# A change to a kernel

A Trainium2 kernel in raw Bass. Each change is traced through the code before it is run; then its result is given, and at the end why.

## The inputs

From the reference program:

~~~python
D_MODEL = 1024
BATCH = 1
SEQ = 1024
DEPTH = 1
CHUNK = 64
Q_BLOCK = 128
RET_HEADS = 4
RET_DK = 128
RET_DV = 256
RET_QK = RET_HEADS * RET_DK
RET_V = RET_HEADS * RET_DV
FOX_HEADS = 8
FOX_DH = 128
FOX_W = FOX_HEADS * FOX_DH
D_FF = (((8 * D_MODEL + 2) // 3 + 255) // 256) * 256
ROPE_THETA = 10000.0
EPS = 1e-6
SPLIT = (RET_QK, RET_QK, RET_V, RET_V, FOX_W, FOX_W, FOX_W, FOX_HEADS, D_MODEL, D_MODEL)
D_IN = 2 * RET_QK + 2 * RET_V + 3 * FOX_W + FOX_HEADS + 2 * D_MODEL
kernel_name = "hybrid_retention_fox_gated_block"
_drawn_inputs = setup_inputs
def setup_inputs(seed: int = 0) -> dict:
    key = jax.random.key(seed)
    ks = jax.random.split(key, 16)
    f32 = jnp.float32
    L, D = DEPTH, D_MODEL
    nrm = lambda k, shape, fan: jax.random.normal(k, shape, f32) * (fan ** -0.5)
    return {
        "x": jax.random.normal(ks[0], (BATCH, SEQ, D), f32),
        "c": jax.random.normal(ks[1], (BATCH, D), f32),
        "ada_w": nrm(ks[2], (L, D, 6 * D), D) * 0.5,
        "ada_b": 0.01 * jax.random.normal(ks[3], (L, 6 * D), f32),
        "norm1_w": 1.0 + 0.01 * jax.random.normal(ks[4], (L, D), f32),
        "w_in": nrm(ks[5], (L, D, D_IN), D),
        "b_f": 1.0 + 3.0 * jax.random.uniform(ks[6], (L, FOX_HEADS), f32),
        "ret_proj": nrm(ks[7], (L, RET_V, D), RET_V),
        "fox_proj": nrm(ks[8], (L, FOX_W, D), FOX_W),
        "w_out": nrm(ks[9], (L, D, D), D),
        "norm2_w": 1.0 + 0.01 * jax.random.normal(ks[10], (L, D), f32),
        "w_gate": nrm(ks[11], (L, D, D_FF), D),
        "w_up": nrm(ks[12], (L, D, D_FF), D),
        "w_down": nrm(ks[13], (L, D_FF, D), D_FF),
        "norm_f_w": 1.0 + 0.01 * jax.random.normal(ks[14], (D,), f32),
    }
def setup_inputs(seed=0):
    import zlib
    import numpy as np
    out = dict(_drawn_inputs(seed))
    spreads = {}
    factors = {'ada_b': 5.68, 'norm1_w': 8.0, 'norm2_w': 8.0, 'norm_f_w': 5.761}
    for name, (base, spread) in spreads.items():
        noise = np.random.default_rng([zlib.crc32(name.encode()), seed]).standard_normal(out[name].shape)
        drawn = base * np.exp(spread * noise) if base else spread * noise
        out[name] = __import__('jax').numpy.asarray(drawn.astype(out[name].dtype))
    for name, factor in factors.items():
        out[name] = (out[name] * factor).astype(out[name].dtype)
    return out
~~~

## The kernel

This version passes the check below. Parts that the changes do not touch are left out, as marked.

~~~python
import concourse.bass as bass
from concourse import mybir
from contextlib import ExitStack
import numpy as np
F32 = mybir.dt.float32
F32R = mybir.dt.float32r
ALU = mybir.AluOpType
ACT = mybir.ActivationFunctionType
P = 128
D = 1024
S = 1024
KT = D // P
TT = S // P
HALF = 512
RH, DK, DV, CHUNK = 4, 128, 256, 64
FH, DH = 8, 128
# ... lines 17 to 22 left out
RET_TILES = 8
T_RET = 0
T_FF = T_RET + RET_TILES * RH
T_FOX = T_FF + 3
FOX_TILES = 4
T_WO = T_FOX + FOX_TILES * (FH - 1) + 2
SLOTS = 4
PAIR_TILES = 6
# ... lines 31 to 33 left out
CHUNKS = [(0, 3), (3, 4), (7, 4)]
RC = P + 4
def host_constants():
    half = DK // 2
# ... lines 38 to 57 left out
def hybrid_block(nc, x, c, ada_w, ada_b, norm1_w, w_in, b_f, ret_proj, fox_proj, w_out, norm2_w,
# ... lines 59 to 76 left out
    with ctx:
        def sb(name, shape, dt=F32, stack=ctx):
            return stack.enter_context(nc.sbuf_tensor("b_" + name, shape, dt))
        def sem(name):
            return ctx.enter_context(nc.semaphore(name))
        def f(ap):
            return ap.bitcast(F32)
        ps = ctx.enter_context(nc.psum_tensor("ps", [P, 8, HALF], F32))
# ... lines 85 to 92 left out
        spare = sb("spare", [P, 1])
        cvec = sb("cvec", [P, KT])
        cact = sb("cact", [P, KT])
        bf = sb("bf", [FH, 1])
# ... lines 97 to 100 left out
        def carve(kb):
            st = ExitStack()
            sb(f"pad{next(pads)}", [P, kb * 256], F32, st)
            return st
        st = ExitStack()
# ... lines 106 to 108 left out
        st.close()
        act_q = [None] * Q7
        for q, kb in enumerate((64, 80, 168, 184, 200, 136, 152)):
            st = carve(kb)
            act_q[q] = sb(f"act_q{q}", [P, 2, KT // 2, HALF], F32R, st)
            st.close()
        st = carve(96)
        quad_t = sb("quad_t", [P, 4, HALF], F32, st)
        st.close()
        st = carve(32)
        f2x = sb("f2x", [P, 2, S], F32R, st)
        st.close()
        st = carve(216)
        nfrow = sb("nfrow", [P, D], F32, st)
        st.close()
        st = carve(96)
        fb = sb("fb", [P, 3, 2, HALF], F32, st)
        snap = sb("snap", [P, 3, HALF], F32, st)
        cb = sb("cb", [P, 3, HALF], F32, st)
        fsum = sb("fsum", [P, 2, HALF], F32, st)
        fu = sb("fu", [P, 3, 2, HALF], F32R, st)
        st.close()
        st = carve(96)
        kept = sb("kept", [P, 20, HALF], F32R, st)
        st.close()
        da, db = [None] * 3, [None] * 3
        for n, (ka, kb) in enumerate(((64, 80), (168, 184), (200, 136))):
            st = carve(ka)
            da[n] = sb(f"da{n}", [P, 4, 2, HALF], F32R, st)
            st.close()
            st = carve(kb)
            db[n] = sb(f"db{n}", [P, 2, 4, HALF], F32R, st)
            st.close()
        dr = [None] * 4
        for n, kb in enumerate((40, 48, 56, 32)):
            st = carve(kb)
            dr[n] = sb(f"dr{n}", [P, 4, HALF], F32, st)
            st.close()
        st = carve(152)
# ... lines 148 to 150 left out
        st = carve(108)
        dn3 = sb("dn3", [P, 4, HALF], F32, st)
        st.close()
        st = ExitStack()
        res2 = sb("res2", [P, TT, D], F32, st)
        st.close()
        st = carve(64)
# ... lines 158 to 160 left out
        hT = sb("hT", [P, 2, KT, S], F32R)
        w_split = sb("w_split", [P, SLOTS, 2, 1024], F32R)
# ... lines 163 to 169 left out
        st = ExitStack()
# ... lines 171 to 175 left out
        st = ExitStack()
# ... lines 177 to 185 left out
        gT = sb("gT", [P, 2, S], F32, st)
        rope = sb("rope", [P, 2, S], F32, st)
        rc = sb("rc", [P, RC], F32, st)
        rss = sb("rss", [P, 4, TT], F32, st)
        st.close()
        vT = vt_ro[:, :].rearrange("p (e s) -> p e s", e=2)
        ro = vt_ro[:, :].rearrange("p (b e) -> p b e", e=DV)
        st = ExitStack()
        fq2 = sb("fq2", [P, 2, S], F32R, st)
        fk2 = sb("fk2", [P, 2, S], F32R, st)
        fv2 = sb("fv2", [P, 2, TT, DH], F32R, st)
        fvT = sb("fvT", [P, S], F32, st)
        probs = sb("probs", [P, TT * (TT + 1) // 2 * P], F32, st)
        pT2 = sb("pT2", [P, 3, 2, HALF], F32R, st)
        fy2 = sb("fy2", [P, 2, S], F32R, st)
        negf = sb("negf", [P, S], F32, st)
        smax = sb("smax", [P, 5, TT], F32, st)
        wd = sb("wd", [P, 2, D], F32, st)
        wd_sum = sb("wd_sum", [P, HALF], F32, st)
        grow2 = sb("grow2", [P, D], F32, st)
        st.close()
        fz = probs[0:FH, 0:3 * S].rearrange("p (a s) -> p a s", a=3)
# ... lines 208 to 214 stand in the diff
        f2 = sb("f2", [P, 2, 2, S], F32R, st)
        ga = sb("ga", [P, 2, HALF], F32, st)
        gb = sb("gb", [P, 2, HALF], F32, st)
        fin = sb("fin", [P, 2, HALF], F32, st)
        mret = sb("mret", [P, 2, S], F32, st)
        grow = sb("grow", [P, D], F32, st)
        st.close()
# ... lines 222 to 224 left out
        w_hi = [sem(f"w_hi{i}") for i in range(SLOTS)]
        w_ready = [sem(f"w_ready{i}") for i in range(SLOTS)]
        w_used = [sem(f"w_used{i}") for i in range(SLOTS)]
# ... lines 228 to 245 left out
        n_tr, n_hi, n_lo = (sem(f"n_{k}") for k in ("tr", "hi", "lo"))
# ... lines 247 to 250 left out
        r_job, r_sw, r_m, r_chain, r_rot, r_hi, r_qk = (
            sem(f"r_{k}") for k in ("job", "sw", "m", "chain", "rot", "hi", "qk"))
        r_v, r_g, r_sc, r_st, r_sthi, r_stlo = (sem(f"r_{k}") for k in ("v", "g", "sc", "st", "sthi", "stlo"))
        r_tr, r_trhi, r_trlo = (sem(f"r_{k}") for k in ("tr", "trhi", "trlo"))
        r_inc, r_state, r_stahi, r_stalo = (sem(f"r_{k}") for k in ("inc", "state", "stahi", "stalo"))
        r_out, r_ro, r_ss, r_ms, r_rt, r_rg, r_ron = (
            sem(f"r_{k}") for k in ("out", "ro", "ss", "ms", "rt", "rg", "ron"))
# ... lines 258 to 263 stand in the diff
            sem(f"a_{k}") for k in ("job", "qkhi", "qk", "v", "tr", "vhi", "vlo"))
        a_nf, a_s, a_t, a_neg, a_e, a_r, a_p = (sem(f"a_{k}") for k in ("nf", "s", "t", "neg", "e", "r", "p"))
        a_pt, a_pthi, a_ptlo, a_pv, a_yhi, a_ylo, a_pj, a_acc = (
            sem(f"a_{k}") for k in ("pt", "pthi", "ptlo", "pv", "yhi", "ylo", "pj", "acc"))
        pair_sems = {k: {n: sem(f"{k}_{n}") for n in (
            "job", "ga", "gm", "gb", "gbm", "f", "hi", "lo", "pj", "acc", "grow")} for k in "o"}
# ... lines 270 to 284 left out
        AFTER_QK = 4 * RH
        h_sum, h_hi, h_lo, x_sum = r_sc, r_st, r_sthi, r_stlo
        AFTER_ST = 2 * RH
# ... lines 288 to 329 left out
        def loaded(c):
            m0, n_m = CHUNKS[c]
# ... lines 332 to 338 left out
        PAIRS = FT // 2
# ... lines 340 to 362 left out
        def down_raw(eng, g):
# ... lines 364 to 374 left out
            m0, n_m = CHUNKS[c]
            eng.dma_start(dr[g % 4][:, 0:n_m], down_units_d[l, m0:m0 + n_m].rearrange("m p c -> p m c")).then_inc(d_raw[g % 4], 16)
        def down_units(eng, c, l):
# ... lines 378 to 382 left out
            m0, n_m = loaded(c)
# ... lines 384 to 400 left out
        def _(sp):
# ... lines 402 to 426 left out
            def load(src, base, j, it=0, per=0, cols=True):
                n = base + j
                slot, turn = slot_turn(base, j - 2, it, per)
                if not isinstance(turn, int) or n >= 2:
                    sp.wait_ge(w_ready[slot], turn + 1)
                dst = w_stage[:, n % 2, :]
                if cols:
                    dst = dst.rearrange("p (k c) -> p k c", c=P)
# ... lines 435 to 468 left out
            def wd_load(m):
                src = wdown[ds(m * 2 * P, 2 * P), :].rearrange("(e p) d -> p e d", p=P)
# ... lines 471 to 473 left out
            def wd_store(m):
                def store(l, made, src):
                    dst = down_rows[ds((m + l * PAIRS) * P, P), :]
# ... lines 477 to 529 left out
            slot, turn = slot_turn(T_WO, 4 + PAIR_TILES * (KT // 2 - 2) + 3)
# ... lines 531 to 578 left out
        def _(pool):
            pool.memset(ada_acc[:, :], 0.0).then_inc(s_azero, 1)
            def split(base, j, it=0, per=0, scaled=False):
                slot, turn = slot_turn(base, j, it, per)
                n = base + j
                src = w_stage[:, n % 2, :]
                hi, lo = w_split[:, slot, 0, :], w_split[:, slot, 1, :]
                pool.wait_ge(w_loaded[n % 2], 16 * (it * (per // 2) + n // 2) + 16)
                if scaled:
                    pool.tensor_tensor(src, src, grow[:, :], ALU.mult).then_inc(w_g, 1)
                return slot, turn, src, hi, lo
            def finish(base, j, part):
                slot, turn, src, hi, lo = part
                if may_follow(turn):
                    pool.wait_ge(w_used[slot], turn)
                pool.tensor_tensor(spare[0:1, :], src[0:1, 0:1], src[0:1, 0:1], ALU.add)
                pool.tensor_scalar(hi, src, 1.0, None, ALU.mult).then_inc(w_hi[slot], 1)
                pool.wait_ge(w_hi[slot], turn + 1)
                pool.tensor_tensor(lo, src, f(hi), ALU.subtract).then_inc(w_ready[slot], 1)
            def tile(base, j, it=0, per=0):
                finish(base, j, split(base, j, it, per))
            def scaled_tile(base, j, count, it=0, per=0):
                part = split(base, j, it, per, scaled=True)
                pool.wait_ge(w_g, count)
# ... lines 603 to 606 left out
            for ch in range(2):
                pool.memset(ada_acc2[:, ch, :], 0.0).then_inc(s_azero, 1)
            for j in range(4, RET_TILES):
                tile(T_RET, j)
# ... lines 611 to 617 stand in the diff
                pool.memset(macc[:, k, :], 0.0).then_inc(s_mzero, 1)
            pool.wait_ge(s_grow2, 16)
            def wd_make(m):
                made = 6 * m
                b11, b12, b21, b22 = wd_block(0, 0), wd_block(0, 1), wd_block(1, 0), wd_block(1, 1)
                pool.wait_ge(wd_in, 16 * m + 16)
                pool.tensor_tensor(wd[:, 0, :], wd[:, 0, :], grow2[:, :], ALU.mult).then_inc(wd_made, 1)
                pool.wait_ge(wd_made, made + 1)
                pool.tensor_tensor(wd_sum[:, :], b12, b11, ALU.subtract).then_inc(wd_made, 1)
                pool.tensor_tensor(wd[:, 1, :], wd[:, 1, :], grow2[:, :], ALU.mult).then_inc(wd_made, 1)
                pool.wait_ge(wd_made, made + 3)
                pool.tensor_tensor(b12, b22, b12, ALU.subtract).then_inc(wd_made, 1)
                pool.wait_ge(wd_out[0], 32 * m + 32)
                pool.tensor_tensor(b11, b22, wd_sum[:, :], ALU.subtract).then_inc(wd_made, 1)
                pool.wait_ge(wd_made, made + 5)
                pool.tensor_tensor(b21, b21, b11, ALU.subtract).then_inc(wd_made, 1)
            with pool.Fori(0, WD_TWICE) as h:
# ... lines 635 to 640 left out
            with pool.Fori(WD_TWICE, FH - 1) as h:
# ... lines 642 to 648 left out
            def pair_splits(base, pairs, sems, scaled_before):
# ... lines 650 to 667 left out
                for half in range(2):
                    pool.wait_ge(sems["ga"], n + half + 1)
                    pool.tensor_tensor(ga[:, half, :], ga[:, half, :], mret[:, 1, half * HALF:(half + 1) * HALF],
                                       ALU.mult).then_inc(sems["gm"], 1)
                part = split(end, 1, scaled=True)
                pool.wait_ge(sems["f"], n)
                for half in range(2):
                    pool.wait_ge(sems["gb"], n + half + 1)
                    pool.tensor_tensor(gb[:, half, :], gb[:, half, :], macc[:, KT - 1, half * HALF:(half + 1) * HALF],
                                       ALU.mult).then_inc(sems["gbm"], 1)
                    pool.wait_ge(sems["gbm"], n + half + 1)
                    pool.wait_ge(sems["gm"], n + half + 1)
                    pool.wait_ge(sems["lo"], n + half - 1)
                    pool.tensor_tensor(fin[:, half, :], ga[:, half, :], gb[:, half, :], ALU.add).then_inc(sems["f"], 1)
# ... lines 682 to 723 left out
        def _(pe):
            def mm(o, l, r, start, stop):
                return pe.matmul(o, l, r, start=start, stop=stop)
# ... lines 727 to 732 left out
            def blk(t):
                return slice(t * P, (t + 1) * P)
            def job_part(bank, place, half, m0, m1):
                for m in range(m0, m1):
                    k, which = m // 3, m % 3
                    w = w_split[:, place[0], int(which == 2), blk(k)]
                    a = hT[:, int(which == 1), k, half * HALF:(half + 1) * HALF]
                    last = mm(ps[:, bank, :], w, a, m == 0, m == 23)
                return last
            def job_end(last, half, place, s):
                last.then_inc(s if half == 0 else w_used[place[0]], 1)
            def job(bank, place, half, s):
                if half == 0:
                    pe.wait_ge(w_ready[place[0]], place[1] + 1)
                job_end(job_part(bank, place, half, 0, 24), half, place, s)
# ... lines 748 to 757 left out
            def first_jobs(places):
                for place in places:
                    pe.wait_ge(w_ready[place[0]], place[1] + 1)
                for half in range(2):
# ... lines 762 to 767 left out
                    for j in range(2):
                        job_end(last[j], half, places[j], r_job)
            pe.wait_ge(s_const, 80)
            pe.wait_ge(s_identr, 3)
            def vectors(n):
                pe.wait_ge(s_aused, (n + 1) * KT)
                for b in range(KT):
                    at = ada_cols(n * KT).start + b * P
                    last = mm(ps[:, n, b:b + 1], ada_acc[:, at:at + P], ones[:, :], True, True)
# ... lines 777 to 781 left out
            def later_vectors():
# ... lines 783 to 786 left out
                for b in range(KT, 3 * KT):
                    mm(ps[:, 0, b:b + 1], ada_acc2[:, b // 16, blk(b % 16)], ones[:, :], True, True)
                for r, at in enumerate((0, D)):
                    for q in range(2):
                        last = mm(ps[0:1, 4 + 2 * r + q, :], ones[:, :],
                                  ada_acc2[:, r, at + q * HALF:at + (q + 1) * HALF], True, True)
                last.then_inc(s_mod, 1)
# ... lines 794 to 800 stand in the diff
                    u = 2 * j + half
                    if u < 2:
                        pe.wait_ge(r_g, h * 4)
                    elif u < 6:
                        pe.wait_ge(r_m, h * 4 + (2 * u - 7 if first else u - 1))
# ... lines 806 to 809 left out
                    job(u % 2, place[j], half, r_job)
                if first:
                    pe.wait_ge(s_modT, 2)
                    first_jobs(place[0:2])
                else:
                    rest_begun(place[0], r_job)
                    ret_job(0, 1)
                for j in (1, 2):
                    if not (first and j == 1):
# ... lines 819 to 837 left out
                for n in range(4):
                    e, q = n // 2, n % 2
                    if n == 0:
                        pe.wait_ge(w_ready[place[4][0]], place[4][1] + 1)
# ... lines 842 to 878 left out
                pe.wait_ge(w_ready[place[5][0]], place[5][1] + 1)
                pe.wait_ge(r_g, h * 4 + 1)
                job_part(0, place[5], 0, 0, 16)
# ... lines 882 to 884 left out
                job_end(job_part(0, place[5], 0, 16, 24), 0, place[5], r_job)
# ... lines 886 to 888 left out
                job_part(1, place[5], 1, 0, 18)
                for u in range(4):
# ... lines 891 to 895 left out
                    for b in range(4):
                        last = pe.transpose(ps[:, 2 + e, blk(b)], ro[:, 4 * q + b, blk(e)], ident)
                    last.then_inc(r_rtr, 1)
                    if u == 1:
                        job_end(job_part(1, place[5], 1, 18, 24), 1, place[5], None)
                if first:
                    later_vectors()
                pe.wait_ge(w_ready[following[0]], following[1] + 1)
# ... lines 904 to 910 stand in the diff
                    q, k = u // KT, u % KT
                    if k == 0:
                        pe.wait_ge(r_ylo, h * 4 + 2 * q + 2)
                    if first and u == 0:
# ... lines 915 to 917 left out
                    for e in range(2):
                        slot = place[6 + e][0]
                        last = product(ps[:, 4 + u % 4, :], pair(w_split[:, slot], blk(k)),
                                       pair(kst[:, e], slice(q * HALF, (q + 1) * HALF)), e == 0, e == 1)
                        if u == 15:
                            last.then_inc(w_used[slot], 1)
# ... lines 924 to 935 stand in the diff
                        pe.wait_ge(g_z, half + 1)
                    else:
                        pe.wait_ge(a_qk, half + 1)
                    job(half, place[j], half, a_job)
            pe.wait_ge(r_ym, 4 * RH)
            pe.wait_ge(r_acc, 16 * RH)
            steps = [(0, s) for s in range(4)] + [(1, s) for s in range(8)]
            def fox_head(base, h, more):
# ... lines 944 to 947 left out
                def v_transposes(q):
                    pe.wait_ge(a_v, h * 2 + q + 1)
                    for b in range(4):
                        last = pe.transpose(ps[:, 6 + q, blk(b)], fvT[:, blk(4 * q + b)], ident)
                    last.then_inc(a_tr, 1)
                p_wo = slot_turn(T_WO, 0)
                def next_part(m0, m1):
                    if not more:
                        for m in range(m0, m1):
                            half, at = m // 24, m % 24
                            if at == 0 and half == 0:
                                pe.wait_ge(w_ready[p_wo[0]], p_wo[1] + 1)
                            if at == 0:
                                pe.wait_ge(a_v, h * 2 + half + 1)
                            last = job_part(half, p_wo, half, at, at + 1)
                            if at == 23:
                                job_end(last, half, p_wo, pair_sems["o"]["job"])
                        return
                    for m in range(m0, m1):
                        j, half, at = m // 48, m // 24 % 2, m % 24
                        if at == 0:
                            if half == 0:
                                pe.wait_ge(w_ready[p_next[j][0]], p_next[j][1] + 1)
# ... lines 971 to 978 left out
                pe.wait_ge(w_ready[p_v[0]], p_v[1] + 1)
# ... lines 980 to 998 left out
                def p_transposes(n):
# ... lines 1000 to 1004 left out
                    for t in range(max(4 * g, s), 4 * g + 4):
                        at = (t * (t + 1) // 2 + s) * P
# ... lines 1007 to 1023 left out
                slot, turn = p_out
# ... lines 1025 to 1039 left out
            def pair_stage(base, pairs, s, bread):
                def first(e, which, i, place):
# ... lines 1042 to 1046 left out
                def second(i, places):
                    def part(u, e):
                        t, q = u // 2, u % 2
                        slot = places[e][0]
# ... lines 1051 to 1185 left out
        def _(act):
            def half_of(buf, half):
                return buf[:, half * HALF:(half + 1) * HALF]
# ... lines 1189 to 1193 left out
            def norm_rows(n, rows, xn, ready=None, scale=True, skip=()):
                for t in range(TT + 2):
# ... lines 1196 to 1203 left out
                    if t >= 2 and scale and t - 2 not in skip:
                        act.wait_ge(n_r, n * TT + t - 1)
                        act.activation(xn[:, t - 2, :], rows[:, t - 2, :], ACT.Copy,
                                       scale=stat[:, 3, t - 2:t - 1]).then_inc(n_xn, 1)
            def norm_hi():
                act.wait_ge(s_amul, 1)
                act.wait_ge(s_modT, 2)
                for u in range(1, 16, 2):
                    k = norm_unit(u)[1]
                    act.wait_ge(n_tr, u + 1)
                    act.activation(turned(u), ps[:, 4 + u % 4, :].rearrange("p (b c) -> p b c", c=P), ACT.Identity,
                                   scale=amul[:, k:k + 1], bias=modT[:, k:k + 1]).then_inc(n_tmp[1], 1)
# ... lines 1216 to 1230 left out
            def ret_head(h, first):
# ... lines 1232 to 1246 left out
                def out_copy(b):
                    act.wait_ge(r_out, h * 8 + b + 1)
                    act.activation(ro[:, b, :], ps[:, 6 + b % 2, 0:DV], ACT.Copy).then_inc(r_ro, 1)
# ... lines 1250 to 1253 left out
                for i, u in enumerate(turn_order(first)):
# ... lines 1255 to 1259 left out
                    act.activation(rsw[P // 2:P, :], ps[0:P // 2, bank, :], ACT.Copy).then_inc(r_sw, 1)
                    act.wait_ge(r_rot, h * 4 + i + 1)
                    dst = rq2[:, 0, :] if j == 0 else kst[:, 0, 0, :]
                    act.activation(half_of(dst, half), rm[:, i % 2, :], ACT.Copy).then_inc(r_hi, 1)
                v_copy(2)
                for q in range(2):
                    act.wait_ge(r_st, h * 2 + q + 1)
                    act.activation(half_of(kst[:, 1, 0], q), rm[:, q, :], ACT.Copy).then_inc(r_sthi, 1)
                v_copy(3)
                for q in range(2):
                    act.wait_ge(r_tr, h * 6 + q + 1)
                    act.activation(kd2[:, 0, 4 * q:4 * q + 4, :],
                                   ps[:, 2 + q, :].rearrange("p (b d) -> p b d", d=P), ACT.Copy,
                                   scale=rc[:, P:P + 1]).then_inc(r_trhi, 1)
                for n in range(4):
                    e, q = n // 2, n % 2
                    act.wait_ge(r_tr, h * 6 + n + 3)
                    act.activation(rv2[:, 0, 4 * q:4 * q + 4, e * P:(e + 1) * P],
                                   ps[:, 2 + q, :].rearrange("p (b d) -> p b d", d=P), ACT.Copy).then_inc(r_trhi, 1)
# ... lines 1279 to 1298 left out
                for u in range(4):
# ... lines 1300 to 1303 left out
                    act.activation(half_of(kst[:, e, 0], q), rm[:, u % 2, :], ACT.Copy).then_inc(r_yhi, 1)
                if first:
# ... lines 1306 to 1309 left out
            ret_head(0, True)
            with act.Fori(0, RH - 1) as i:
                ret_head(i + 1, False)
            act.wait_ge(r_const, 32 + 16 * RH)
            act.wait_ge(r_acc, 16 * RH)
            act.dma_start(ret_merge, macc[:, :, :].rearrange("p k s -> p (k s)")).then_inc(r_spill, 16)
# ... lines 1316 to 1329 stand in the diff
                act.activation(half_of((fq2, fk2)[j][:, 0], half), ps[:, half, :], ACT.Copy,
                               scale=DH ** -0.5 if j == 0 else 1.0).then_inc(a_qkhi, 1)
            for n in range(4):
                qk_hi(n, 0, 1, place[1:])
            act.wait_ge(g_scan, SCANNED)
# ... lines 1335 to 1337 left out
            def fox_head(base, h, more):
# ... lines 1339 to 1341 left out
                def v_copy(half):
                    unit_wait(a_job, h * 3 + 3, half, p_v)
                    act.activation(half_of(fvT, half), ps[:, half, :], ACT.Copy).then_inc(a_v, 1)
                def v_hi(q):
                    act.wait_ge(a_tr, h * 2 + q + 1)
                    act.activation(fv2[:, 0, 4 * q:4 * q + 4, :],
                                   ps[:, 6 + q, :].rearrange("p (b d) -> p b d", d=P), ACT.Copy).then_inc(a_vhi, 1)
                for t in range(TT):
# ... lines 1350 to 1352 left out
                    at = t * (t + 1) // 2 * P
                    p = probs[:, at:at + (t + 1) * P]
# ... lines 1355 to 1360 left out
                def y_hi(g):
                    act.wait_ge(a_pv, h * 12 + (4, 12)[g])
                    act.activation(half_of(fy2[:, 0], g), ps[:, 6 + g, :], ACT.Copy).then_inc(a_yhi, 1)
                for n, (g, s) in enumerate([(0, s) for s in range(4)] + [(1, s) for s in range(8)]):
# ... lines 1365 to 1368 left out
                    act.activation(pT2[:, n % 3, 0, c0:], ps[:, 4 + n % 2, c0:], ACT.Copy).then_inc(a_pthi, 1)
# ... lines 1370 to 1379 left out
            act.wait_ge(a_acc, 16 * FH + 1)
            act.dma_start(grow[:, :], g_rows[0:1, :].partition_broadcast(P)).then_inc(pair_sems["o"]["grow"], 16)
            for e in range(2):
                act.dma_start(mret[:, e, :], ret_merge[:, e * S:(e + 1) * S]).then_inc(o_mret[e], 16)
            act.dma_start(resid[:, :, :], x_v).then_inc(s_xagain, 16)
            def sigmoids(i, e, which, place, s):
                for half in range(2):
                    n = 4 * i + 2 * e + half
                    unit_wait(s["job"], 4 * i + 2 * e + 1 + which, half, place)
                    if which == 0 and n >= 2:
                        act.wait_ge(s["f"], n - 1)
                    act.activation((ga, gb)[which][:, half, :], ps[:, 2 * which + half, :], ACT.Sigmoid).then_inc(
# ... lines 1392 to 1400 left out
            def weight_hi(n):
# ... lines 1402 to 1405 left out
                if u in (0, 3, 6):
                    act.wait_ge(u_raw[p % 2], 32 * (p // 2) + 32)
                    j, e = {0: (0, 0), 3: (0, 1), 6: (1, 1)}[u]
                    src = r[:, j, 4 * e:4 * e + 4, :].rearrange("p k c -> p (k c)")
                elif u in (1, 2):
                    act.wait_ge(u_sum, AFTER_QK + 4 * p + u)
                    src = wsum[:, u - 1, :]
                else:
                    act.wait_ge(u_sum, AFTER_QK + 4 * p + u - 1)
                    src = r[:, 5 - u, 4 * (u - 4):4 * (u - 4) + 4, :].rearrange("p k c -> p (k c)")
# ... lines 1416 to 1419 left out
                elif n >= 8:
                    slot, turn = slot_turn(T_WO, 4 + PAIR_TILES * (KT // 2 - 1) + 1)
                    act.wait_ge(w_used[slot], turn + 1)
                act.activation(wu[:, n % RING, 0, :], src, ACT.Copy).then_inc(u_hi, 1)
            def pair_act(base, pairs, s, body, before):
                first = [slot_turn(base, j) for j in range(4)]
# ... lines 1426 to 1454 left out
            def mod_block(d):
                act.wait_ge(h_tr, AFTER_QK + KT + d + 1)
                act.activation(macc[:, 4:8, d * P:(d + 1) * P], ps[:, 4 + d % 4, :].rearrange("p (b c) -> p b c", c=P),
                               ACT.Identity, scale=amul[:, d:d + 1],
                               bias=modT[:, 3 * KT + d:3 * KT + d + 1]).then_inc(h_mda, 1)
# ... lines 1460 to 1482 left out
            def f_hi(m, l):
# ... lines 1484 to 1491 left out
                if m == LAST:
                    src = (x[:, 0], y[:, 0], fsum[:, 0], fsum[:, 1], x[:, 1], fb[:, 1, 0], y[:, 1])[l]
# ... lines 1494 to 1500 left out
                src = (x[:, 0], y[:, 0], fsum[:, 0], fsum[:, 1], x[:, 1], y[:, 0], y[:, 1])[l]
# ... lines 1502 to 1620 left out
        def _(dve):
            def half_of(buf, half):
                return buf[:, half * HALF:(half + 1) * HALF]
            def tt(o, a, b, op):
                return dve.tensor_tensor(o, a, b, op)
            def lo(dst_lo, value, dst_hi):
# ... lines 1627 to 1685 left out
            def ada_sums(first, units):
                for n in units if first else ():
# ... lines 1688 to 1691 left out
                    if n < early:
                        dve.wait_ge(s_early[n], 16)
                        src = ada_early[n]
                    else:
                        dve.wait_ge(s_aload2[n % 2], 16 * ((n - early) // 2) + 16)
                        src = ada_ring2[:, n % 2, :]
# ... lines 1698 to 1701 left out
            def ret_head(h, first):
# ... lines 1703 to 1747 left out
                for n in range(4):
                    e, q = n // 2, n % 2
                    at = (slice(None), slice(4 * q, 4 * q + 4), slice(e * P, (e + 1) * P))
                    dve.wait_ge(r_trhi, h * 6 + n + 3)
                    lo(rv2[:, 1][at], ps[:, 2 + q, :].rearrange("p (b d) -> p b d", d=P),
                       rv2[:, 0][at]).then_inc(r_trlo, 1)
                def state_step(b):
# ... lines 1755 to 1758 left out
                    else:
                        dve.scalar_tensor_tensor(out=state, in0=state, scalar=rc[:, P + 3:P + 4],
                                                 in1=ps[:, 4 + b % 2, 0:DV], op0=ALU.mult,
                                                 op1=ALU.add).then_inc(r_state, 1)
                    dve.wait_ge(r_stahi, h * 7 + b + 1)
                    lo(state2[:, b % 3, 1, :], state, state2[:, b % 3, 0, :]).then_inc(r_stalo, 1)
# ... lines 1765 to 1768 left out
                dve.tensor_scalar(rss[:, 1, :], rss[:, 0, :], rc[:, P + 2:P + 3], EPS,
                                  ALU.mult, ALU.add).then_inc(r_ms, 1)
# ... lines 1771 to 1773 left out
                dve.tensor_scalar(rss[:, 3, :], rss[:, 3, :], rc[:, P + 1:P + 2], None, ALU.mult).then_inc(r_rg, 1)
                dve.wait_ge(r_rg, h * 2 + 2)
                for q in range(2):
                    o = ro[:, 4 * q:4 * q + 4, :]
                    tt(o, o, rss[:, 3, 4 * q:4 * q + 4].unsqueeze(2).to_broadcast([P, 4, DV]),
                       ALU.mult).then_inc(r_ron, 1)
                ada_sums(first, [14, 15])
                def y_lo(u):
                    q, e = u // 2, u % 2
                    dve.wait_ge(r_yhi, h * 4 + u + 1)
                    lo(half_of(kst[:, e, 1], q), rm[:, u % 2, :], half_of(kst[:, e, 0], q)).then_inc(r_ylo, 1)
                for u in range(4):
# ... lines 1786 to 1792 left out
                    tt(rm[:, u % 2, :], ps[:, 2 + e, :], half_of(gT[:, e], q), ALU.mult).then_inc(r_ym, 1)
# ... lines 1794 to 1796 left out
                if first:
# ... lines 1798 to 1802 left out
                for u in range(16):
# ... lines 1804 to 1806 left out
                    else:
                        dve.wait_ge(w_used[place[7][0]], place[7][1] + 1)
                    o = half_of(macc[:, k], q)
                    if first:
                        if u == 4:
                            dve.wait_ge(s_rowout, 16)
                        dve.tensor_copy(o, ps[:, 4 + u % 4, :]).then_inc(r_acc, 1)
                    else:
                        tt(o, ps[:, 4 + u % 4, :], o, ALU.add).then_inc(r_acc, 1)
# ... lines 1816 to 1849 stand in the diff
                   tots[0][:, 15:47].unsqueeze(2).to_broadcast([FH, 32, 32]), ALU.add).then_inc(g_scan, 1)
            def fox_qk_lo(n, count):
                j, half = n // 2, n % 2
                buf = (fq2, fk2)[j]
                dve.wait_ge(a_qkhi, count)
# ... lines 1855 to 1867 stand in the diff
                def normed(t):
                    at = t * (t + 1) // 2 * P
                    dve.wait_ge(a_e, h * 8 + t + 1)
                    dve.reciprocal(smax[:, 3, t:t + 1], smax[:, 2, t:t + 1]).then_inc(a_r, 1)
                    dve.wait_ge(a_r, h * 8 + t + 1)
                    p = probs[:, at:at + (t + 1) * P]
                    dve.tensor_scalar(p, p, smax[:, 3, t:t + 1], None, ALU.mult).then_inc(a_p, 1)
                def v_lo(q):
                    dve.wait_ge(a_vhi, h * 2 + q + 1)
                    lo(fv2[:, 1, 4 * q:4 * q + 4, :], ps[:, 6 + q, :].rearrange("p (b d) -> p b d", d=P),
# ... lines 1878 to 1880 left out
                for t in range(TT):
                    n, at = (t + 1) * P, t * (t + 1) // 2 * P
                    dve.wait_ge(a_s, h * 8 + t + 1)
                    own = scores[:, t * P:n]
                    tt(own, own, causal_s[:, :], ALU.add).then_inc(a_masked, 1)
                    dve.wait_ge(a_masked, h * 8 + t + 1)
                    dve.tensor_copy(smax[:, 4, t:t + 1], ps[:, 2, 0:1])
                    dve.tensor_tensor_reduce(probs[:, at:at + n], scores[:, :n], negf[:, :n], 1.0, -3.0e38,
                                             ALU.add, ALU.max, smax[:, 0, t:t + 1]).then_inc(a_t, 1)
                    dve.wait_ge(a_t, h * 8 + t + 1)
                    dve.tensor_scalar(smax[:, 1, t:t + 1], smax[:, 0, t:t + 1], -1.0, None,
                                      ALU.mult).then_inc(a_neg, 1)
# ... lines 1893 to 1896 left out
                def y_lo(g):
                    dve.wait_ge(a_yhi, h * 2 + g + 1)
                    lo(half_of(fy2[:, 1], g), ps[:, 6 + g, :], half_of(fy2[:, 0], g)).then_inc(a_ylo, 1)
                for n, (g, s) in enumerate([(0, s) for s in range(4)] + [(1, s) for s in range(8)]):
                    c0 = max(0, s - 4 * g) * P
                    dve.wait_ge(a_pthi, h * 12 + n + 1)
                    lo(pT2[:, n % 3, 1, c0:], ps[:, 4 + n % 2, c0:], pT2[:, n % 3, 0, c0:]).then_inc(a_ptlo, 1)
# ... lines 1904 to 1911 left out
                slot, turn = slot_turn(base, 3 if more else 1, h, FOX_TILES)
                for u in range(16):
# ... lines 1914 to 1918 left out
                    else:
                        dve.wait_ge(w_used[slot], turn + 1)
                    o = half_of(macc[:, k], q)
                    tt(o, ps[:, 2 + u % 4, :], o, ALU.add).then_inc(a_acc, 1)
# ... lines 1923 to 1977 left out
            def pair_dve(base, pairs, s, body, after):
                col = 1 if base == T_WO else 2
                dve.memset(begun[:, col:col + 1], 0.0).then_inc(s["acc"], 1)
                first = [slot_turn(base, j) for j in range(4)]
# ... lines 1982 to 2064 left out
            def f_lo(m, l):
# ... lines 2066 to 2069 left out
                if m == LAST:
                    src = (x[:, 0], y[:, 0], fsum[:, 0], fsum[:, 1], x[:, 1], fb[:, 1, 0], y[:, 1])[l]
# ... lines 2072 to 2075 left out
                src = (x[:, 0], y[:, 0], fsum[:, 0], fsum[:, 1], x[:, 1], y[:, 0], y[:, 1])[l]
# ... lines 2077 to 2177 left out
            for c in range(len(CHUNKS)):
                last = c == len(CHUNKS) - 1
                for l in range(Q7):
# ... lines 2181 to 2184 left out
                    at = 24 * c
# ... lines 2186 to 2235 left out
~~~

## The check

Each version is built for the chip and then run in the instruction-level simulator with its race detector on. The run must end, and the outputs must be finite and agree with the reference within bounds. A version can fail by a data race, a semaphore race, a deadlock, NaN or inf, wrong values, a read of memory that it has not written, or a refusal by the build. The simulator fills memory that was never written with NaN and refuses most reads of bytes that still belong to an earlier tile.

## Change 1, to the kernel above

~~~diff
--- before.py
+++ after.py
@@ -208,7 +208,8 @@
         runs = [probs[0:FH, at:at + 32 * 48].rearrange("p (n w) -> p n w", w=48) for at in (3 * S, 0)]
         tots = [probs[0:FH, 2 * S + at:2 * S + at + 48] for at in (0, 48)]
         fcum = probs[0:FH, 3 * S:4 * S]
-        SCANNED = 16
+        SCANNED = 22
+        FF_LOW = 32
         st = ExitStack()
         resid = sb("resid", [P, TT, D], F32, st)
         ntmp = sb("ntmp", [P, 4, HALF], F32, st)
@@ -258,6 +259,7 @@
         r_rtr, r_ym, r_yhi, r_ylo, r_pj, r_acc = (sem(f"r_{k}") for k in ("rtr", "ym", "yhi", "ylo", "pj", "acc"))
         r_spill = sem("r_spill")
         a_masked = sem("a_masked")
+        g_sum = sem("g_sum")
         g_job, g_z, g_abs, g_exp, g_ln, g_scan, g_store = (
             sem(f"g_{k}") for k in ("job", "z", "abs", "exp", "ln", "scan", "store"))
         a_job, a_qkhi, a_qk, a_v, a_tr, a_vhi, a_vlo = (
@@ -611,7 +613,17 @@
             with pool.Fori(0, RH - 1) as i:
                 for j in range(RET_TILES):
                     tile(T_RET, j, i + 1, RET_TILES)
-            for j in range(3):
+            def forget_tile():
+                slot, turn, src, hi, lo = split(T_FF, 0)
+                pool.wait_ge(w_used[slot], turn)
+                pool.tensor_tensor(spare[0:1, :], src[0:1, 0:1], src[0:1, 0:1], ALU.add)
+                pool.tensor_scalar(hi, src, 1.0, None, ALU.mult).then_inc(w_hi[slot], 1)
+                pool.wait_ge(w_hi[slot], turn + 1)
+                by_block = hi.rearrange("p (k c) -> p k c", c=P)
+                pool.tensor_tensor(by_block[:, :, FF_LOW:FF_LOW + FH], src.rearrange("p (k c) -> p k c", c=P)[:, :, 0:FH],
+                                   f(by_block[:, :, 0:FH]), ALU.subtract).then_inc(w_ready[slot], 1)
+            forget_tile()
+            for j in (1, 2):
                 tile(T_FF, j)
             pool.wait_ge(r_spill, 16)
             for k in range(KT):
@@ -794,7 +806,14 @@
             BEGUN = 16
             def rest_begun(place, s):
                 job_end(job_part(0, place, 0, BEGUN, 24), 0, place, s)
-            def ret_head(h, first):
+            FF_BEGUN = 14
+            def forget_part(place, half, m0, m1):
+                for m in range(m0, m1):
+                    k, which = m // 2, m % 2
+                    last = mm(ps[:, half, :], w_split[:, place[0], 0, blk(k)],
+                              hT[:, which, k, half * HALF:(half + 1) * HALF], m == 0, m == 2 * KT - 1)
+                return last
+            def ret_head(h, first, forget=False):
                 place = [slot_turn(T_RET, j, h, RET_TILES) for j in range(RET_TILES)]
                 following = slot_turn(T_RET, RET_TILES, h, RET_TILES)
                 def ret_job(j, half):
@@ -904,7 +923,10 @@
                 pe.wait_ge(r_g, h * 4 + 3)
                 if first:
                     pe.wait_ge(s_modT, 3)
-                job_part(0, following, 0, 0, BEGUN)
+                if forget:
+                    forget_part(following, 0, 0, FF_BEGUN)
+                else:
+                    job_part(0, following, 0, 0, BEGUN)
                 for slot, turn in place[6:]:
                     pe.wait_ge(w_ready[slot], turn + 1)
                 for u in range(16):
@@ -924,12 +946,13 @@
                     if u < 15:
                         last.then_inc(r_pj, 1)
             ret_head(0, True)
-            with pe.Fori(0, RH - 1) as i:
+            with pe.Fori(0, RH - 2) as i:
                 ret_head(i + 1, False)
+            ret_head(RH - 1, False, True)
             place = [slot_turn(T_FF, j) for j in range(3)]
             pe.wait_ge(r_g, 4 * RH)
-            rest_begun(place[0], g_job)
-            job(1, place[0], 1, g_job)
+            job_end(forget_part(place[0], 0, FF_BEGUN, 2 * KT), 0, place[0], g_job)
+            job_end(forget_part(place[0], 1, 0, 2 * KT), 1, place[0], g_job)
             for j in (1, 2):
                 for half in range(2):
                     if j == 1:
@@ -1316,14 +1339,15 @@
             place = [slot_turn(T_FF, j) for j in range(3)]
             for half in range(2):
                 unit_wait(g_job, 1, half, place[0])
+                act.activation(half_of(fz[:, 1], half), ps[FF_LOW:FF_LOW + FH, half, :], ACT.Copy)
                 act.activation(half_of(fz[:, 0], half), ps[0:FH, half, :], ACT.Identity,
                                bias=bf[:, 0:1]).then_inc(g_z, 1)
-            act.wait_ge(g_z, 2)
-            act.activation(fz[:, 1, :], fz[:, 0, :], ACT.Abs).then_inc(g_abs, 1)
-            act.wait_ge(g_abs, 1)
-            act.activation(fz[:, 2, :], fz[:, 1, :], ACT.Exp, scale=-1.0).then_inc(g_exp, 1)
-            act.wait_ge(g_exp, 1)
-            act.activation(fz[:, 1, :], fz[:, 2, :], ACT.Ln, bias=1.0).then_inc(g_ln, 1)
+                act.wait_ge(g_sum, half + 1)
+                act.activation(half_of(fz[:, 1], half), half_of(fz[:, 0], half), ACT.Abs).then_inc(g_abs, 1)
+                act.wait_ge(g_abs, half + 1)
+                act.activation(half_of(fz[:, 2], half), half_of(fz[:, 1], half), ACT.Exp, scale=-1.0).then_inc(g_exp, 1)
+                act.wait_ge(g_exp, half + 1)
+                act.activation(half_of(fz[:, 1], half), half_of(fz[:, 2], half), ACT.Ln, bias=1.0).then_inc(g_ln, 1)
             def qk_hi(n, base_count, job_count, p_of):
                 j, half = n // 2, n % 2
                 unit_wait(a_job, job_count + j, half, p_of[j])
@@ -1816,34 +1840,33 @@
             ret_head(0, True)
             with dve.Fori(0, RH - 1) as i:
                 ret_head(i + 1, False)
-            dve.wait_ge(g_abs, 1)
-            dve.tensor_scalar(fz[:, 0, :], fz[:, 0, :], 0.0, None, ALU.min).then_inc(g_scan, 1)
-            dve.memset(runs[0][:, :, 0:16], 0.0).then_inc(g_scan, 1)
-            def scan_start():
-                dve.wait_ge(g_ln, 1)
-                dve.wait_ge(g_scan, 2)
-                tt(runs[0][:, :, 16:48], fz[:, 1, :].rearrange("p (n w) -> p n w", w=32),
-                   fz[:, 0, :].rearrange("p (n w) -> p n w", w=32), ALU.subtract).then_inc(g_scan, 1)
-                dve.wait_ge(g_scan, 3)
-                dve.memset(runs[1][:, :, 0:16], 0.0)
-                for half in range(2):
-                    last = dve.memset(tots[half][:, 0:16], 0.0)
-                last.then_inc(g_scan, 1)
-            def scan(levels):
+            def forget_sum(half):
+                dve.wait_ge(g_z, half + 1)
+                tt(half_of(fz[:, 0], half), half_of(fz[:, 0], half), half_of(fz[:, 1], half), ALU.add).then_inc(g_sum, 1)
+            def forget_min(half):
+                dve.wait_ge(g_abs, half + 1)
+                dve.tensor_scalar(half_of(fz[:, 0], half), half_of(fz[:, 0], half), 0.0, None, ALU.min).then_inc(g_scan, 1)
+            def runs_of(half, i, at):
+                return runs[i][:, 16 * half:16 * half + 16, 16 - at:48 - at]
+            def scan_start(half, count):
+                dve.wait_ge(g_ln, half + 1)
+                dve.wait_ge(g_scan, count)
+                tt(runs_of(half, 0, 0), half_of(fz[:, 1], half).rearrange("p (n w) -> p n w", w=32),
+                   half_of(fz[:, 0], half).rearrange("p (n w) -> p n w", w=32), ALU.subtract).then_inc(g_scan, 1)
+            def scan(half, levels, count):
                 for lv in levels:
-                    d = 1 << lv
-                    src, dst = runs[lv % 2], runs[1 - lv % 2]
-                    dve.wait_ge(g_scan, 4 + lv)
-                    tt(dst[:, :, 16:48], src[:, :, 16:48], src[:, :, 16 - d:48 - d], ALU.add).then_inc(g_scan, 1)
+                    src, dst = lv % 2, 1 - lv % 2
+                    dve.wait_ge(g_scan, count + lv - levels[0])
+                    tt(runs_of(half, dst, 0), runs_of(half, src, 0), runs_of(half, src, 1 << lv), ALU.add).then_inc(g_scan, 1)
             def scan_totals():
-                dve.wait_ge(g_scan, 9)
+                dve.wait_ge(g_scan, 15)
                 tt(tots[1][:, 16:48], runs[1][:, :, 47], tots[0][:, 15:16].to_broadcast([FH, 32]), ALU.add).then_inc(g_scan, 1)
                 for lv in range(4):
                     d = 1 << lv
                     src, dst = tots[1 - lv % 2], tots[lv % 2]
-                    dve.wait_ge(g_scan, 10 + lv)
+                    dve.wait_ge(g_scan, 16 + lv)
                     tt(dst[:, 16:48], src[:, 16:48], src[:, 16 - d:48 - d], ALU.add).then_inc(g_scan, 1)
-                dve.wait_ge(g_scan, 14)
+                dve.wait_ge(g_scan, 20)
                 tt(tots[0][:, 16:48], tots[1][:, 16:48], tots[1][:, 0:32], ALU.add).then_inc(g_scan, 1)
                 dve.wait_ge(g_scan, SCANNED - 1)
                 tt(fcum.rearrange("p (n w) -> p n w", w=32), runs[1][:, :, 16:48],
@@ -1855,13 +1878,24 @@
                 dve.scalar_tensor_tensor(out=half_of(buf[:, 1], half), in0=ps[:, half, :],
                                          scalar=DH ** -0.5 if j == 0 else 1.0, in1=f(half_of(buf[:, 0], half)),
                                          op0=ALU.mult, op1=ALU.subtract).then_inc(a_qk, 1)
-            scan_start()
-            scan(range(2))
+            forget_sum(0)
+            for i in range(2):
+                dve.memset(runs[i][:, :, 0:16], 0.0)
+            for half in range(2):
+                last = dve.memset(tots[half][:, 0:16], 0.0)
+            last.then_inc(g_scan, 1)
+            forget_min(0)
+            scan_start(0, 2)
+            scan(0, range(2), 3)
+            forget_sum(1)
+            scan(0, range(2, 4), 5)
+            forget_min(1)
+            scan(0, range(4, 5), 8)
+            scan_start(1, 9)
+            scan(1, range(5), 10)
             fox_qk_lo(0, 1)
-            scan(range(2, 4))
+            scan_totals()
             fox_qk_lo(1, 2)
-            scan(range(4, 5))
-            scan_totals()
             fox_qk_lo(2, 3)
             fox_qk_lo(3, 4)
             def fox_head(base, h, more):
~~~

### Trace

1. Hunks in order.
 - Constants: `SCANNED` 16 to 22; `FF_LOW = 32`. `runs`, `tots`, `fcum` stay where they were in `probs`.
 - New semaphore `g_sum`.
 - Pool: `forget_tile` replaces `tile(T_FF, 0)`. It writes the whole hi half and then 8 low-part columns at 32 to 39 of each block of the hi half.
 - PE: `forget_part` (16 matmuls, banks 0 and 1), begun with 14 inside head 3. The loop shrinks to `Fori(0, RH - 2)` plus a static head 3.
 - ACT: per half, a Copy from PSUM partitions 32 to 39 into `fz[:, 1]`, then Identity, Abs, Exp and Ln by halves.
 - DVE: the scan is split by halves, with `forget_sum`, `forget_min` and early memsets of `runs` and `tots`.

2. Pool. T_FF = 0 + 8*4 = 32. With 4 slots the existing scheme puts tile 32 in slot 0 at turn 8. `pool.wait_ge(w_used[slot], turn)` is kept, and `w_hi` and `w_ready` each still rise by one. Does the second write race the first inside hi? `pool.wait_ge(w_hi[slot], turn + 1)` stands between them, so the low part reads a finished hi. Columns 32 to 39 and 0 to 7 do not overlap. The operands are SBUF, shaped [128, 8, 8], with no PSUM on Pool. The lo half of the slot stays unrefreshed; `forget_part` indexes only `w_split[:, place[0], 0, ...]`, so it is not read for this tile.

3. PE. `following` for head 3 is tile 32 again, and `pe.wait_ge(w_ready[following[0]], following[1] + 1)` precedes it. m runs 0 to 13 into bank 0 with start at m = 0; later 14 and 15 follow with stop at 15. Half 1 runs 0 to 15 in bank 1 after `pe.wait_ge(r_g, 4 * RH)`. The loop gives heads 1 and 2, and the static call gives 3, so all four heads are made. Head 2 still begins head 3's first job with 16 of 24 steps, which `rest_begun` in head 3 ends. `job_end` gives `g_job` 1 for half 0 and a `w_used` increment for half 1, as the old pair did. Rows 0 to 7 hold the hi product and rows 32 to 39 the lo product, so their sum is the intended logit.

4. ACT and bank reuse. The job for j = 1 waits `g_z` at half + 1. The Copy of rows 32 to 39 carries no increment, but it precedes the Identity that does. The Trainium skill's PSUM page gives ScalarE a strict FIFO queue; the Identity is the later one on it. A read from partitions 32 to 39 written at 0 to 7 has the same form as `rsw[P // 2:P, :]` from `ps[0:P // 2, bank, :]`. ScalarE may read PSUM. No trouble appears here on the printed lines.

5. Semaphore counts on DVE for `g_scan`: memset group 1, min(0) 2, start(0) waits 2 and gives 3. Levels 0 and 1 give 4 and 5, levels 2 and 3 give 6 and 7, min(1) gives 8. Level 4 waits 8 and gives 9, start(1) waits 9 and gives 10, and its five levels give 15. Totals wait 15 and give 16, the four levels give 20, the last total step gives 21, and the final add waits 21 and gives 22 = `SCANNED`. The counts agree.

6. Can it deadlock? ACT half 0 needs `g_sum` 1, from `forget_sum(0)`, which needs only `g_z` 1. ACT half 1 needs `g_sum` 2, from `forget_sum(1)`, which follows scan levels needing only `g_ln` 1. `g_z` 2 comes after Ln of half 0, which needs nothing later on DVE. PE needs `g_z` for its j = 1 jobs and `a_qk` for j = 2, and that chain leads back through ACT only to the j = 1 jobs. No cycle.

7. Where do the scan buffers lie? `fz = probs[0:FH, 0:3 * S]` puts `fz[:, 0]` at columns 0 to 1023, `fz[:, 1]` at 1024 to 2047 and `fz[:, 2]` at 2048 to 3071. `runs` uses `for at in (3 * S, 0)`: `runs[0]` is 3072 to 4607 and `runs[1]` is 0 to 1535. `tots` starts at 2 * S, so it is 2048 to 2143. Thus `runs[1]` lies over all of `fz[:, 0]` and half of `fz[:, 1]`, and `tots` over the start of `fz[:, 2]`.

8. How did the removed code keep these apart? It read `fz[:, 0]` and `fz[:, 1]` in the subtract, waited `dve.wait_ge(g_scan, 3)`, and only then cleared `runs[1]` and `tots`. That subtract itself waited `g_ln` 1, so ACT was done with every part of `fz`. The new order drops this guard.

9. New order by hand, half 0. `forget_sum(0)` writes columns 0 to 511 and raises `g_sum` to 1. Next, with no wait, `dve.memset(runs[i][:, :, 0:16], 0.0)` for i = 1 zeroes columns 0 to 15, 48 to 63, and so on up to 1488 to 1503. ACT, freed by `g_sum` 1, runs Abs on columns 0 to 511 into 1024 to 1535. Is that read ordered with the memset? The next wait on DVE is `g_abs` in `forget_min(0)`, after the memsets; ACT's last wait is on `g_sum`, raised before them. Neither line closes it. ACT reads 0 to 15 while DVE writes them, and Abs's output at 1024 to 1535 also meets the memset's blocks there.

10. Likewise `dve.memset(tots[half][:, 0:16], 0.0)` writes 2048 to 2063 and 2096 to 2111. Exp of half 0 writes 2048 to 2559 after only `g_abs` 1, which does not depend on that memset.

11. Later, level 0 of half 0 writes `runs[1]` columns 16 to 47 of blocks 0 to 15, up to column 767. `fz[:, 0]` half 1 occupies 512 to 1023, and ACT's Identity for half 1 writes it after its own `g_exp` 2-free chain; nothing ties it to that DVE write. Correction to that wording: before the half 1 Identity, ACT has waited only `g_job`/`w_used`, `g_sum` 1, `g_abs` 1 and `g_exp` 1. None is raised by the scan. Even a lucky order would lose logits, since zeroed columns of `fz[:, 0]` feed min and subtract.

12. Weighing: Pool, PE, PSUM and the counts hold. The unordered memset of `runs[1]` against ACT's Abs is present in the wait structure on every schedule, and the race detector should meet it before outputs are compared. Wrong values would follow behind it. The forecast is a data race in `probs`.

Verdict before the run: it fails with a data race (chance of passing: 3 in 100).

### Result

The version failed with a data race.

~~~text
RaceCondition: Single-core race (core 0)
WRITE(b_probs) without proper synchronization with prior op READ(b_probs) which is DVE instruction #353, but this WRITE is only synchronized with DVE instructions through #352.
Prior Instruction I-12107 : DVE TensorTensor wait:S[g_z]>=1 out=[dt.float32@b_probs_set:[[4608, 8], [1, 512]]] in=[dt.float32@b_probs_set:[[4608, 8], [1, 512]], dt.float32@b_probs_set+1024:[[4608, 8], [1, 512]]] op=AluOpType.add  update:S[g_sum]++1
Current Instruction I-12109 : DVE Memset out=[dt.float32@b_probs_set:[[4608, 8], [48, 32], [1, 16]]] mode=Const constant=0 
~~~

## Trying a fix

Step 9 found it. Prior I-12107 is `forget_sum(0)` reading `fz[:, 0]`; current I-12109 is the `runs[1]` memset at offset 0 of `b_probs`. DVE synchronization reaching only #352 leaves #353 uncovered. The split scan needs disjoint buffers, covering steps 10 and 11 too.

~~~diff
--- before.py
+++ after.py
@@ -205,7 +205,7 @@
         grow2 = sb("grow2", [P, D], F32, st)
         st.close()
-        fz = probs[0:FH, 0:3 * S].rearrange("p (a s) -> p a s", a=3)
-        runs = [probs[0:FH, at:at + 32 * 48].rearrange("p (n w) -> p n w", w=48) for at in (3 * S, 0)]
-        tots = [probs[0:FH, 2 * S + at:2 * S + at + 48] for at in (0, 48)]
+        fz = [probs[0:FH, 0:S], fvT[0:FH, :], negf[0:FH, :]]
+        runs = [probs[0:FH, at:at + 32 * 48].rearrange("p (n w) -> p n w", w=48) for at in (3 * S, 3 * HALF)]
+        tots = [probs[0:FH, S + at:S + at + 48] for at in (0, 48)]
         fcum = probs[0:FH, 3 * S:4 * S]
         SCANNED = 22
@@ -1340,13 +1340,13 @@
             for half in range(2):
                 unit_wait(g_job, 1, half, place[0])
-                act.activation(half_of(fz[:, 1], half), ps[FF_LOW:FF_LOW + FH, half, :], ACT.Copy)
-                act.activation(half_of(fz[:, 0], half), ps[0:FH, half, :], ACT.Identity,
+                act.activation(half_of(fz[1], half), ps[FF_LOW:FF_LOW + FH, half, :], ACT.Copy)
+                act.activation(half_of(fz[0], half), ps[0:FH, half, :], ACT.Identity,
                                bias=bf[:, 0:1]).then_inc(g_z, 1)
                 act.wait_ge(g_sum, half + 1)
-                act.activation(half_of(fz[:, 1], half), half_of(fz[:, 0], half), ACT.Abs).then_inc(g_abs, 1)
+                act.activation(half_of(fz[1], half), half_of(fz[0], half), ACT.Abs).then_inc(g_abs, 1)
                 act.wait_ge(g_abs, half + 1)
-                act.activation(half_of(fz[:, 2], half), half_of(fz[:, 1], half), ACT.Exp, scale=-1.0).then_inc(g_exp, 1)
+                act.activation(half_of(fz[2], half), half_of(fz[1], half), ACT.Exp, scale=-1.0).then_inc(g_exp, 1)
                 act.wait_ge(g_exp, half + 1)
-                act.activation(half_of(fz[:, 1], half), half_of(fz[:, 2], half), ACT.Ln, bias=1.0).then_inc(g_ln, 1)
+                act.activation(half_of(fz[1], half), half_of(fz[2], half), ACT.Ln, bias=1.0).then_inc(g_ln, 1)
             def qk_hi(n, base_count, job_count, p_of):
                 j, half = n // 2, n % 2
@@ -1843,8 +1843,8 @@
             def forget_sum(half):
                 dve.wait_ge(g_z, half + 1)
-                tt(half_of(fz[:, 0], half), half_of(fz[:, 0], half), half_of(fz[:, 1], half), ALU.add).then_inc(g_sum, 1)
+                tt(half_of(fz[0], half), half_of(fz[0], half), half_of(fz[1], half), ALU.add).then_inc(g_sum, 1)
             def forget_min(half):
                 dve.wait_ge(g_abs, half + 1)
-                dve.tensor_scalar(half_of(fz[:, 0], half), half_of(fz[:, 0], half), 0.0, None, ALU.min).then_inc(g_scan, 1)
+                dve.tensor_scalar(half_of(fz[0], half), half_of(fz[0], half), 0.0, None, ALU.min).then_inc(g_scan, 1)
             def runs_of(half, i, at):
                 return runs[i][:, 16 * half:16 * half + 16, 16 - at:48 - at]
@@ -1852,6 +1852,6 @@
                 dve.wait_ge(g_ln, half + 1)
                 dve.wait_ge(g_scan, count)
-                tt(runs_of(half, 0, 0), half_of(fz[:, 1], half).rearrange("p (n w) -> p n w", w=32),
-                   half_of(fz[:, 0], half).rearrange("p (n w) -> p n w", w=32), ALU.subtract).then_inc(g_scan, 1)
+                tt(runs_of(half, 0, 0), half_of(fz[1], half).rearrange("p (n w) -> p n w", w=32),
+                   half_of(fz[0], half).rearrange("p (n w) -> p n w", w=32), ALU.subtract).then_inc(g_scan, 1)
             def scan(half, levels, count):
                 for lv in levels:
~~~

In `probs`, logits take columns 0 to 1023, `tots` 1024 to 1119, `runs[1]` 1536 to 3071 and `runs[0]` 3072 to 4607. `fvT` and `negf` lend disjoint scratch before their fox uses. Counts and total space stay unchanged. Risks are left-out uses of `fz`, earlier accesses to the borrowed bytes, and hidden faults in the new matmuls; the printed waits on `r_acc`, `g_job` and `g_scan` make passing likely. Chance of passing: 80 in 100.

The patched version passed the check.

The run confirms that disjoint scan buffers remove the reported overlap and that the whole change then passes; the patched version was not run on a chip. This is a cure: no wait was added, and the split by halves stays. What it gives up is independence: `fvT` must stay free until the subtract of `scan_start(1)` has read it, and `negf` until the Ln of half 1 has. For `fvT` the printed `act.wait_ge(g_scan, SCANNED)` sees to it; the fill of `negf` is left out.

## Why change 1 failed

The rule comes from the message: for these two DVE instructions, the write needs a synchronisation with the earlier read of the same bytes, even on one engine. Before the change, the first subtract waited for `g_ln`, and `dve.wait_ge(g_scan, 3)` then stood between it and the clear.

A chip would be harmed, by the code: the memset comes before `forget_min(0)` on the same queue, so min reads zeros for logits in the cleared columns, and ACT's Abs is unordered with it. Not run.

The trace in hindsight. The forecast was right. Steps 7 to 9 decide it: the overlap, the dropped guard and the unguarded memset. The pair named in advance was not the one reported: step 12 says "The unordered memset of `runs[1]` against ACT's Abs" is what "the race detector should meet", but the detector first named the memset against the DVE's own `forget_sum(0)`. Step 9 saw "with no wait" between those two yet asked only about ACT, so "Step 9 found it" in the fix holds for the memset and the missing wait, not for the reported pair. The Abs pair is real in the code but was not reported. Nor were the `tots` memset against Exp (step 10) and level 0 reaching over half 1 of `fz[:, 0]` (step 11); the patched version has neither, nor the lost logits. Step 2's slot 0, turn 8 rests on the unprinted `slot_turn`.

To carry over. When a write to a buffer that aliases others is moved earlier, list the columns it covers and check each read or write of them that is still to finish, including the same engine's preceding instruction, for a wait that orders the two.
